# A change to a kernel

A Trainium2 kernel in raw Bass. Each change is traced through the code before it is run; then its result is given, and at the end why.

## The inputs

From the reference program:

~~~python
D_MODEL = 1024
BATCH = 1
SEQ = 512
DEPTH = 1
MEM_LEN = 256
HEAD_DIM = 64
CONV_CH = D_MODEL // 4
ATTN_HEADS = (3 * D_MODEL // 4) // HEAD_DIM
ATTN_WIDTH = ATTN_HEADS * HEAD_DIM
MIX_WIDTH = CONV_CH + ATTN_WIDTH
IN_WIDTH = 2 * CONV_CH + 3 * ATTN_WIDTH
CONV_KERNEL = 31
DILATED_BRANCHES = ((128, 1), (512, 4), (2048, 16))
ROPE_THETA = 10000.0
MEM_HEADS = 4
MEM_HEAD_DIM = D_MODEL // MEM_HEADS
N_GROUPS = 4
EXPERTS_PER_GROUP = 8
N_EXPERTS = N_GROUPS * EXPERTS_PER_GROUP
TOP_K = 2
EXPERT_FF = D_MODEL // 2
DISPATCH_BLOCK = 256
NORM_EPS = 1e-6
LN_EPS = 1e-5
N_HEADS_ATTN = 8
D_ATTN = N_HEADS_ATTN * HEAD_DIM
Q_BLOCK = 128
D_SSM = D_MODEL // 2
SSM_GROUP = 16
N_SSM_GROUPS = D_SSM // SSM_GROUP
SSM_STATE = 64
DT_MIN = 1e-3
DT_MAX = 1e-1
N_EXPERT_GROUPS = 4
N_EXPERTS_2 = N_EXPERT_GROUPS * EXPERTS_PER_GROUP
D_EXPERT = D_MODEL // 4
D_IN_PROJ = 3 * D_ATTN + N_HEADS_ATTN + D_SSM + 2 * D_MODEL
EPS = 1e-6
NEG_INF = -1e30
_drawn_inputs = setup_inputs
def setup_inputs(seed=0):
    out = dict(first_inputs(seed))
    for name, value in second_inputs(seed + 1).items():
        if name != "x":
            out[name + "_2"] = value
    return out
def setup_inputs(seed=0):
    import zlib
    import numpy as np
    out = dict(_drawn_inputs(seed))
    spreads = {}
    factors = {'xattn_norm_g': 4.065,
     'mem_norm_g': 3.891,
     'b_router': 5.224,
     'norm_mix_g_2': 3.472,
     'q_norm_g_2': 8.0,
     'k_norm_g_2': 6.496,
     'ssm_A_re_2': 64.0,
     'ssm_B_re_2': 3.155,
     'ssm_B_im_2': 3.254,
     'b_router_group_2': 28.421,
     'b_router_expert_2': 17.942,
     'b_group': 3.398,
     'norm_ffn_g_2': 5.241}
    for name, (base, spread) in spreads.items():
        noise = np.random.default_rng([zlib.crc32(name.encode()), seed]).standard_normal(out[name].shape)
        drawn = base * np.exp(spread * noise) if base else spread * noise
        out[name] = __import__('jax').numpy.asarray(drawn.astype(out[name].dtype))
    for name, factor in factors.items():
        out[name] = (out[name] * factor).astype(out[name].dtype)
    return out
~~~

## The kernel

This version passes the check below. Parts that the changes do not touch are left out, as marked.

~~~python
import math
from contextlib import ExitStack
import numpy as np
import concourse.bass as bass
from concourse import mybir
P = 128
F32 = mybir.dt.float32
I32 = mybir.dt.int32
ACT = mybir.ActivationFunctionType
ALU = mybir.AluOpType
AX = mybir.AxisListType.X
D = 1024
SEQ = 512
T = SEQ // P
KD = D // P
# ... lines 16 to 23 left out
NE = 32
NG = 4
EG = NE // NG
SLOT = 64
NOV = 16
NPAIR = NE // 2 + NOV // 2
FF1 = 512
FF2 = 256
# ... lines 32 to 38 left out
EXPERT_RING = 6
WORK = 12288
# ... lines 41 to 58 left out
for _name, _w in [
    ("ln_g", CONV), ("ln_b", CONV),
    ("down_g", NG), ("down_e", NE), ("iota_slot", P), ("iota_block", NOV + 1), ("iota_chunk", CH),
    ("first_row", NE), ("over_row", NE), ("over_step", SEQ // SLOT - 1), ("iota_over", NOV),
# ... lines 63 to 66 left out
def split_two_pi():
    c1 = 6.28125
    c2 = float(np.float32(int((TWO_PI - c1) * 2 ** 19)) / np.float32(2 ** 19))
    return c1, c2, TWO_PI - c1 - c2
def shared_semaphores():
    shared = {}
    total = {}
    for tag, tiles in (("n1", 4), ("n4", 2), ("nm", 4), ("n5", 0), ("n6", 0), ("n7", 0), ("n9", 0)):
        names = (("sumsq", tiles), ("var", 1), ("rstd", 1), ("xn", tiles), ("turned", KD))
        if not tiles:
            names = (("sumsq", 2 * T), ("var", T), ("rstd", T), ("xn", T), ("turned", T))
        for what, n in names:
            shared[f"{tag}_{what}"] = (f"norm_{what}", total.get(what, 0))
            total[what] = total.get(what, 0) + n
    counts = {}
    for tag, n in (("a1", HEADS * T), ("n5", 0), ("x5", MEM_HEADS * T), ("n6", 0), ("n7", 0), ("f2", 8 * T), ("n9", 0)):
        if not n:
            for what, family, m in (("added", "masked", T if tag == "n7" else 2 * T), ("xa", "probs", T),
                                    ("hd", "pT", T), ("ha", "out", 1 if tag == "n7" else T)):
                shared[f"{tag}_{what}"] = (f"attn_{family}", counts.get(family, 0))
                counts[family] = counts.get(family, 0) + m
            continue
        for what in ("scores", "masked", "probs", "turned", "pT", "rden", "pv", "out"):
            if tag == "x5" and what in ("masked", "rden"):
                continue
            shared[f"{tag}_{what}"] = (f"attn_{what}", counts.get(what, 0))
            counts[what] = counts.get(what, 0) + (KD if tag == "x5" and what in ("pv", "out") else n)
    for family, tags in (("sum", (("g1", 24), ("m4", 12), ("r3", 8), ("q5", 8), ("r5", 8), ("u", 4), ("glu", 4),
                                  ("fox", 12), ("mx", 32), ("r8", 8))),
                         ("out", (("g1", 24), ("m4", 12), ("fox", 12)))):
        base = 0
        for tag, n in tags:
            shared[f"{tag}_{family}"] = (f"dense_{family}", base)
            base += n
    for what, n in (("gexp", 2), ("gshift", 1), ("hmid", 16 * T), ("logits", T), ("onehot", T), ("ranks", T + 1),
                    ("slots", 3), ("table", 2), ("xinit", 16 * T), ("egate", 1), ("gtab", 1), ("gslot", 1)):
        shared[f"{what}9"] = (f"{what}6", n)
    shared["wr9_in"] = ("wr6_in", 16)
    for g in range(NG):
        shared[f"yadd9_{g}"] = (f"yadd6_{g}", 16 * EG)
    for what, family, first, n in (("lt", "sp_exp", 3, T), ("lsum", "k_done", 4, T), ("rowtok", "sp_ang", 1, 1),
                                   ("planned", "sp_tab", 1, 1)):
        shared[f"{what}6"] = (family, first)
        shared[f"{what}9"] = (family, first + n)
    for what, n in (("up", NE), ("silu", NE), ("hready", NE), ("hturned", NE), ("hTready", NE), ("ysum", NE),
                    ("yready", NE), ("xturned", NE // 2), ("xready", NE // 2)):
# ... lines 113 to 120 stand in the diff
    return shared
SHARED = shared_semaphores()
def recycled_semaphores():
    names = [f"over6_{what}" for what in ("turned", "xready", "up_0", "up_1", "upsum", "silu", "hready", "hturned",
# ... lines 125 to 133 stand in the diff
RECYCLED = recycled_semaphores()
def build(nc, a, out):
    es = ExitStack()
    with es:
        def sb(name, shape, dt=F32):
            return es.enter_context(nc.sbuf_tensor(name, shape, dt))
        sems = {}
        def S(name):
            name = RECYCLED.get(name, name)
            name = SHARED.get(name, (name, 0))[0]
            if name not in sems:
                sems[name] = es.enter_context(nc.semaphore(name))
            return sems[name]
        def since(name):
            return SHARED.get(name, (name, 0))[1]
# ... lines 149 to 157 stand in the diff
        ident = sb("ident", [P, P])
        junk = sb("junk", [P, D])
        junk2 = spare[:, 0:D]
        st = sb("st", [P, 64])
        halves = sb("halves", [P, 16])
# ... lines 163 to 166 left out
        class Area:
            def __init__(self, start=0):
                self.at = start
            def take(self, *shape):
                n = int(np.prod(shape))
                v = work[:, self.at:self.at + n]
                self.at += n
                assert self.at <= WORK, self.at
                if len(shape) == 2:
                    v = v.rearrange("p (a b) -> p a b", a=shape[0])
                if len(shape) == 3:
                    v = v.rearrange("p (a b c) -> p a b c", a=shape[0], b=shape[1])
# ... lines 179 to 219 left out
        place = {}
# ... lines 221 to 261 left out
        def norm_act(tag, src, width, tiles, dst, gain, at=0, eps=EPS):
            for t in range(tiles):
                nc.scalar.activation(junk[:, 0:width], src(t), ACT.Square,
                                     accum_out=st[:, at + t:at + t + 1]).then_inc(S(tag + "_sumsq"), 1)
# ... lines 266 to 271 left out
        def norm_dve(tag, src, width, tiles, mid, dst, gain, at=0, eps=EPS):
# ... lines 273 to 285 left out
        def norm_pool(tag, tiles, at=0):
# ... lines 287 to 337 left out
        def stage1_pe(pe):
# ... lines 339 to 341 left out
            for g in range(16 + 2):
                if g < 16:
# ... lines 344 to 350 left out
                    wv = weight(f"in{f // 4}")
# ... lines 352 to 387 left out
        def stage1_act(act):
            act.wait_ge(S("x_in"), 16)
# ... lines 390 to 397 left out
            act.wait_ge(S("angles"), 1)
            nc.scalar.activation(sin_t, sin_t, ACT.Sin)
            nc.scalar.activation(cos_t, cos_t, ACT.Sin).then_inc(S("sines"), 1)
            for g in range(24):
# ... lines 402 to 417 left out
                else:
# ... lines 419 to 421 left out
                    if g == 17:
                        act.wait_ge(S("conv_turned"), 1)
                        for i in range(2):
                            nc.scalar.copy(ctok[:, 2 * i:2 * i + 2, :],
                                           ps[:, 6 + i, :].rearrange("p (t n) -> p t n", t=2)).then_inc(S("ctok_in"), 1)
                    if g == 20:
                        act.wait_ge(S("ln_done"), 1)
                        nc.scalar.activation(junk2[:, 0:1024], ctok[:, :, :].rearrange("p t n -> p (t n)"),
                                             ACT.Sigmoid).then_inc(S("ln_sig"), 1)
            end_stage("act", act)
        def stage1_dve(dve):
# ... lines 433 to 440 left out
            dve.wait_ge(S("x_in"), 16)
# ... lines 442 to 447 left out
            dve.drain().then_inc(S("angles"), 1)
# ... lines 449 to 491 left out
            dve.wait_ge(S("ctok_in"), 2)
# ... lines 493 to 504 left out
            dve.tensor_tensor(ctok[:, :, :], ctok[:, :, :], rb("ln_b"), ALU.add).then_inc(S("ln_done"), 1)
            dve.wait_ge(S("ln_sig"), 1)
# ... lines 507 to 650 left out
        def mem_act(act):
            act.wait_ge(S("mem_in"), 16)
# ... lines 653 to 664 left out
        def mem_dve(dve):
            dve.wait_ge(S("mem_in"), 16)
# ... lines 667 to 696 left out
        def s5_scalars_act(act):
            nc.scalar.activation(sc[:, 0, :], col("log_dt", 0, SS), ACT.Exp).then_inc(S("sp_exp"), 1)
            act.wait_ge(S("sp_ra"), 1)
# ... lines 700 to 702 left out
            nc.scalar.activation(sc[:, 5:7, :], sc[:, 5:7, :], ACT.Sin).then_inc(S("sp_sin"), 1)
            act.wait_ge(S("sp_tab"), 1)
            nc.scalar.activation(tab_cs, tab_cs, ACT.Sin).then_inc(S("tab_sin"), 1)
        def s5_scalars_dve(dve):
# ... lines 707 to 712 left out
            dve.sem_inc(S("sp_ra"), 1)
# ... lines 714 to 745 left out
            dve.wait_ge(S("sp_sin"), 1)
# ... lines 747 to 886 left out
        def s5_turned_act(act, n):
# ... lines 888 to 891 left out
            nc.scalar.copy(junk[:, PAIR * (n % 2):PAIR * (n % 2) + PAIR], ps[:, 6, :]).then_inc(S("gt_out"), 1)
            act.wait_ge(S("gt_out"), n + 1)
            act.dma_start(Gm[:, PAIR * i:PAIR * i + PAIR], junk[:, PAIR * (n % 2):PAIR * (n % 2) + PAIR]).then_inc(
# ... lines 895 to 902 left out
        def xattn_pe(pe):
# ... lines 904 to 914 left out
            for i in range(NX + 2):
# ... lines 916 to 933 left out
                if 0 <= j < NX:
                    pe.wait_ge(S("x5_norm"), j + 1)
# ... lines 936 to 941 left out
        def xattn_act(act):
# ... lines 943 to 947 left out
            for i in range(NX + 2):
                if i < NX:
                    act.wait_ge(S("x5_max"), i + 1)
# ... lines 951 to 956 left out
                if i >= 2 and (i - 2) % T == T - 1:
                    h = (i - 2) // T
                    for e in range(2):
                        act.wait_ge(S("x5_pv"), since("x5_pv") + 2 * h + e + 1)
                        nc.scalar.copy(hT[:, 2 * h + e, :], ps[:, 4 + e, :]).then_inc(S("x5_out"), 1)
# ... lines 962 to 964 left out
        def xattn_dve(dve):
            end_stage("dve", dve)
            for i in range(NX + 2):
# ... lines 968 to 975 left out
                if i < NX:
                    dve.wait_ge(S("x5_scores"), since("x5_scores") + i + 1)
                    dve.tensor_reduce(nmax[:, i:i + 1], ps[:, i % 2, 0:MEM], AX, ALU.min).then_inc(S("x5_max"), 1)
                    dve.wait_ge(S("x5_probs"), since("x5_probs") + i + 1)
                    link("dve", dve, dve.reciprocal(rden[:, 16 + i:17 + i], den[:, i:i + 1]))
                    dve.tensor_scalar(pr(i)[:, 0:MEM], pr(i)[:, 0:MEM], rden[:, 16 + i:17 + i], None,
                                      ALU.mult).then_inc(S("x5_norm"), 1)
# ... lines 983 to 1002 left out
        RT = work[:, 9728:WORK]
# ... lines 1004 to 1094 left out
        def resnorm_act(r, n, gain, m=None):
# ... lines 1096 to 1111 left out
            for t in range(T):
# ... lines 1113 to 1118 left out
                if m:
                    act.wait_ge(S(f"{n}_xn"), since(f"{n}_xn") + t + 1)
                    act.wait_ge(S(f"{n}_xa"), since(f"{n}_xa") + t + 1)
                    act.dma_start(hmid[t * P:t * P + P, :], xn[:, t, :]).then_inc(S(f"hmid{m}"), 16)
                    if t < 3:
                        act.dma_start(acc(m)[t * P:t * P + P, :], x[:, t, :]).then_inc(S(f"xinit{m}"), 16)
# ... lines 1125 to 1127 left out
            if m:
# ... lines 1129 to 1132 left out
                act.dma_start(acc(m)[3 * P:SEQ, :], x[:, 3, :]).then_inc(S(f"xinit{m}"), 16)
# ... lines 1134 to 1221 left out
        def slots_dve(m):
# ... lines 1223 to 1227 left out
            L(dve.tensor_tensor(tok_of[:, :, :, :].rearrange("p t c e -> p t (c e)"),
                                E12[:, :, :, :].rearrange("p t c e -> p t (c e)"),
                                tokid[:, :].unsqueeze(2).to_broadcast([P, T, 2 * NE]), ALU.mult))
# ... lines 1231 to 1237 stand in the diff
                        S(f"dve_chain"), 1)
                    chain_n["dve"] += 1
                dve.wait_ge(S("dve_chain"), chain_n["dve"])
                L(dve.tensor_reduce(rk[:, t0:t1, :], late[:, t0:t1, :, :], AX, ALU.add))
                dve.tensor_tensor(A64[:, t0:t1, :, :].rearrange("p t c s -> p (t c) s"),
                                  st[:, 40 + 2 * t0:40 + 2 * t1].unsqueeze(2).to_broadcast([P, 2 * n, SLOT]),
                                  row("iota_slot")[:, 0:SLOT].unsqueeze(1).to_broadcast([P, 2 * n, SLOT]),
# ... lines 1245 to 1252 left out
        def gates_pe(m):
            pe = nc.tensor
            pe.wait_ge(S(f"egate{m}"), since(f"egate{m}") + 1)
            for t in range(T):
                for c in range(2):
                    for h in range(2):
# ... lines 1259 to 1282 stand in the diff
                link("dve", dve, i)
            sh = lambda n: [P, 8, n]
            if piece == 0:
# ... lines 1286 to 1292 left out
                L(dve.tensor_copy(late_rank[:, 0:3, :], ps[:, 7, 0:3 * NE].rearrange("p (t e) -> p t e", t=3)))
                L(dve.tensor_copy(late_rank[:, 3, :], ps[:, 4, 0:NE]))
                L(dve.tensor_copy(cnt[:, 0, :], ps[:, 5, 0:NE]))
# ... lines 1296 to 1303 left out
                dve.tensor_tensor(egate, E12[:, :, :, :].rearrange("p t c e -> p (t c) e"),
                                  gates[:, :].unsqueeze(2).to_broadcast(sh(NE)), ALU.mult).then_inc(S(f"egate{m}"), 1)
            elif piece == 1:
                L(dve.memset(cnt[:, 4, :], 1.0))
                L(dve.memset(rowtok[:, NPAIR:NPAIR + 1], SEQ))
                L(dve.memset(rowdst[:, NE + NOV:NE + NOV + 1], 2 * SEQ))
                steps = [P, NE, SEQ // SLOT - 1]
                L(dve.tensor_tensor(over, cnt[:, 0, :].unsqueeze(2).to_broadcast(steps),
                                    row("over_step").unsqueeze(1).to_broadcast(steps), ALU.is_gt))
                L(dve.tensor_reduce(cnt[:, 1, :].unsqueeze(2), over, AX, ALU.add))
                L(dve.tensor_tensor_scan(cnt[:, 2, :], cnt[:, 4, :], cnt[:, 1, :], 0.0, ALU.mult, ALU.add))
                L(dve.tensor_tensor(cnt[:, 3, :], cnt[:, 2, :], cnt[:, 1, :], ALU.subtract))
                L(dve.scalar_tensor_tensor(cnt[:, 3, :], cnt[:, 3, :], float(SLOT), row("over_row"), ALU.mult, ALU.add))
            elif piece == 2:
                full = [P, T, NE]
                L(dve.scalar_tensor_tensor(te, late_rank, float(SLOT), cnt[:, 3, :].unsqueeze(1).to_broadcast(full),
# ... lines 1320 to 1326 stand in the diff
                L(dve.tensor_scalar(dests[:, :, 2], dests[:, :, 0], -float(NE * SLOT), None, ALU.add))
                L(dve.tensor_tensor(Gb, dests[:, :, 2:3].to_broadcast(sh(NOV + 1)),
                                    row("iota_block").unsqueeze(1).to_broadcast(sh(NOV + 1)), ALU.is_ge))
                L(dve.tensor_tensor(Bb, Gb[:, :, 0:NOV], Gb[:, :, 1:NOV + 1], ALU.subtract))
                L(dve.tensor_reduce(dests[:, :, 1:2], Gb[:, :, 1:NOV + 1], AX, ALU.add))
                L(dve.scalar_tensor_tensor(dests[:, :, 3], dests[:, :, 1], -float(SLOT), dests[:, :, 2], ALU.mult, ALU.add))
            elif piece == 3:
                L(dve.tensor_tensor(Ab, dests[:, :, 3:4].to_broadcast(sh(SLOT)),
                                    row("iota_slot")[:, 0:SLOT].unsqueeze(1).to_broadcast(sh(SLOT)), ALU.is_equal))
                for t in range(T):
                    L(dve.tensor_scalar(Rb[:, 2 * t:2 * t + 2, 0:NOV], Bb[:, 2 * t:2 * t + 2, :], tokid[:, t:t + 1], None,
                                        ALU.mult))
                L(dve.tensor_tensor(Rb[:, :, NOV:2 * NOV], Bb, gates[:, :].unsqueeze(2).to_broadcast(sh(NOV)), ALU.mult))
                dve.sem_inc(S(f"slots{m}"), 1)
                bshape = [1, NOV, NE]
                L(dve.tensor_tensor(be_f[0:1, :, :], row("iota_over")[0:1, :].unsqueeze(2).to_broadcast(bshape),
                                    cnt[0:1, 2, :].unsqueeze(1).to_broadcast(bshape), ALU.is_ge))
                L(dve.tensor_reduce(Gb[0:1, 1, 0:NOV].unsqueeze(2), be_f[0:1, :, :], AX, ALU.add))
                L(dve.tensor_scalar(Gb[0:1, 1, 0:NOV], Gb[0:1, 1, 0:NOV], float(NE - 1), None, ALU.min))
                L(dve.tensor_copy(blk_e[0:1, 0:NOV], Gb[0:1, 1, 0:NOV]))
                L(dve.tensor_scalar(cnt[0:1, 5, 0:1], cnt[0:1, 2, NE - 1:NE], 0.5, 0.25, ALU.mult, ALU.add))
                L(dve.tensor_scalar(cnt[0:1, 5, 0:1], cnt[0:1, 5, 0:1], ROUND, None, ALU.add))
                L(dve.tensor_scalar(n_blk[0:1, 0:1], cnt[0:1, 5, 0:1], -ROUND, None, ALU.add))
            else:
                dve.wait_ge(S(f"table{m}"), since(f"table{m}") + 2)
                tab = ps[:, 5, 448:480]
                for h in range(2):
                    r = slice(64 * h, 64 * h + 64)
                    L(dve.tensor_scalar(rowtok[r, NE // 2:NPAIR], tab[r, 0:NOV].rearrange("p (j h) -> p h j", h=2)[:, h, :],
                                        float(SEQ), None, ALU.add))
                L(dve.tensor_scalar(rowdst[:, NE:NE + NOV], tab[:, 0:NOV], 2.0, col("row_half"), ALU.mult, ALU.add))
                L(dve.tensor_copy(gslot[:, NE:NE + NOV], tab[:, NOV:2 * NOV]))
                dve.sem_inc(S(f"planned{m}"), 1)
        def late_pe(m):
            pe = nc.tensor
            pe.wait_ge(S(f"slots{m}"), since(f"slots{m}") + 3)
            for c in range(8):
                for h in range(2):
                    last = nc.tensor.matmul(ps[64 * h:64 * h + 64, 5, 448:480], Ab[:, c, :], Rb[:, c, :], start=c == 0,
                                            stop=c == 7)
            last.then_inc(S(f"table{m}"), 1)
        def moe_route_pool(pool, m, w):
            after_stage(pool, STAGES_TO_MOE1 if m == 6 else STAGES_TO_MOE2)
            pool.dma_start(RT[:, 0:512], w).then_inc(S(f"wr{m}_in"), 16)
            resnorm_pool(f"n{m}")
        xg = work[:, 0:4 * D].rearrange("p (a n) -> p a n", a=4)
        xTb = work[:, 4 * D:6 * D].rearrange("p (a k s) -> p a k s", a=2, k=KD)
        yb = work[:, 6 * D:8 * D].rearrange("p (a n) -> p a n", a=4)
        gb = work[:, 8 * D:8 * D + 512].rearrange("p (a n) -> p a n", a=2)
        hb = work[:, 8 * D + 512:9 * D].rearrange("p (a n) -> p a n", a=2)
        hTb = work[:, 9 * D:9 * D + 512].rearrange("p (a c s) -> p a c s", a=2, c=2)
        turned_x = ps[:, 2:4, :].rearrange("p a (b s) -> p (a b) s", s=P)
        def expert(o):
            return o % NG * EG + o // NG
# ... lines 1381 to 1394 stand in the diff
        def turn_tile(src):
            for k in range(KD):
                last = nc.tensor.transpose(ps[:, 2 + k // 4, (k % 4) * P:(k % 4) * P + P], src[:, k * P:k * P + P],
                                           ident[:, :])
            return last
        def up_matmuls(bank, xT, up, ff):
            hw = ff // 2
            for k in range(KD):
                for hf in range(2):
                    last = nc.tensor.matmul(ps[64 * hf:64 * hf + 64, bank, 0:ff].rearrange("p (w n) -> p w n", w=2),
                                            xT[:, k, :], up[:, :, k * ff + hf * hw:k * ff + hf * hw + hw],
# ... lines 1406 to 1411 left out
        def down_matmuls(bank, hT_, down, ff):
            nch = ff // 2 // P
            for i in range(2 * nch):
                for hf in range(2):
                    last = nc.tensor.matmul(ps[64 * hf:64 * hf + 64, bank, :],
                                            hT_[:, i % nch, 64 * (i // nch):64 * (i // nch) + 64],
                                            down[:, i, hf * 512:hf * 512 + 512],
# ... lines 1419 to 1425 stand in the diff
                if j:
                    n("xready", j)
                turn_tile(xg[:, j % 4, :]).then_inc(S(f"xturned{m}"), 1)
            pe.sem_inc(S(f"over{m}_upsum"), 2)
            pe.sem_inc(S(f"over{m}_ysum"), 2)
            turn(0)
            for i in range(NE + lag):
                if i == 8:
                    late_pe(m)
                if i < NE:
                    g = 2 * (i % places)
                    pe.wait_ge(S(f"w{m}_{g}"), since(f"w{m}_{g}") + 32 * (i // places + 1))
                    n("xready", i // 2 + 1)
                    if i >= 2:
                        n("hready", i - 1)
                    up_matmuls(i % 2, xTb[:, i // 2 % 2, :, 64 * (i % 2):64 * (i % 2) + 64],
                               expert_views(ff, places, i)[0], ff).then_inc(S(f"up{m}"), 1)
                    if i == 0:
                        gates_pe(m)
                    if i % 2 == 0 and i // 2 + 1 < NE // 2:
                        turn(i // 2 + 1)
                j = i - 1
                if 0 <= j < NE:
                    n("hready", j + 1)
                    if j >= 2:
                        n("hTready", j - 1)
                    turn_h(4 + j % 2, hb[:, j % 2, 0:ff // 2], ff).then_inc(S(f"hturned{m}"), 1)
                j = i - lag
                if j >= 0:
                    g = 2 * (j % places) + 1
                    pe.wait_ge(S(f"w{m}_{g}"), since(f"w{m}_{g}") + 16 * (j // places + 1))
                    n("hTready", j + 1)
                    if j >= 2:
                        n("yready", j - 1)
                    if j == 1:
                        n("gslot", 1)
# ... lines 1462 to 1468 stand in the diff
                if i < NE:
                    n("up", i + 1)
                    if i >= 2:
                        n("hready", i - 1)
                    nc.scalar.activation(gb[:, i % 2, 0:hw], ps[:, i % 2, 0:hw], ACT.Silu).then_inc(S(f"silu{m}"), 1)
                if i == 0:
                    n("gtab", 1)
                    nc.scalar.copy(gslot[:, 0:NE], ps[:, 7, 0:NE]).then_inc(S(f"gslot{m}"), 1)
                    n("gslot", 1)
                j = i - lag
                if j >= 0:
                    n("ysum", j + 1)
                    if j >= 4:
                        act.wait_ge(S(f"yadd{m}_{j % 4}"), since(f"yadd{m}_{j % 4}") + 16 * (j // 4))
                    nc.scalar.activation(yb[:, j % 4, :], ps[:, 6 + j % 2, :], ACT.Identity,
                                         scale=gslot[:, expert(j):expert(j) + 1]).then_inc(S(f"yready{m}"), 1)
                    n("yready", j + 1)
                    e = j + places
                    if e < NE:
                        down = expert_views(ff, places, e)[1].rearrange("p (h c) n -> p h (c n)", h=2)
                        act.dma_start(down, w_down[0, expert(e)].rearrange("(h i c) n -> i h (c n)", h=2, c=hw // P)).then_inc(
                            S(f"w{m}_{2 * (e % places) + 1}"), 16)
        def moe_dve(dve, m, ff, gain, places):
            hw = ff // 2
            n = lambda what, v: dve.wait_ge(S(f"{what}{m}"), since(f"{what}{m}") + v)
            g0 = COLS[gain][0]
            def take_x(j):
                n("xturned", j + 1)
                if j >= 2:
                    n("up", 2 * j - 2)
                dve.tensor_tensor(xTb[:, j % 2, :, :], turned_x,
                                  cols[:, g0:g0 + KD].unsqueeze(2).to_broadcast([P, KD, P]), ALU.mult
                                  ).then_inc(S(f"xready{m}"), 1)
            late_dve(m, 0)
            take_x(0)
            for i in range(NE + 1):
                if i in (2, 3, 4):
                    late_dve(m, i - 1)
                if i < NE:
                    n("silu", i + 1)
                    if i >= 2:
                        n("hturned", i - 1)
                    dve.tensor_tensor(hb[:, i % 2, 0:hw], gb[:, i % 2, 0:hw], ps[:, i % 2, hw:ff], ALU.mult).then_inc(
                        S(f"hready{m}"), 1)
                    if i % 2 == 0 and i // 2 + 1 < NE // 2:
                        take_x(i // 2 + 1)
                j = i - 1
                if j >= 0:
                    n("hturned", j + 1)
                    if j == 9:
                        late_dve(m, 4)
                    if j >= 2:
                        n("ysum", j - 1)
                    dve.tensor_copy(hTb[:, j % 2, 0:hw // P, :],
                                    ps[:, 4 + j % 2, 0:hw].rearrange("p (c s) -> p c s", s=P)).then_inc(
                        S(f"hTready{m}"), 1)
        def moe_pool(pool, m):
            pool.wait_ge(S(f"rowtok{m}"), since(f"rowtok{m}") + 1)
            pool.wait_ge(S(f"hmid{m}"), since(f"hmid{m}") + 16 * T)
            def gather(j):
                if j >= 4:
                    pool.wait_ge(S(f"xturned{m}"), since(f"xturned{m}") + j - 3)
                pool.indirect_dma_start(out=xg[:, j % 4, :], out_offset=None, in_=hmid,
                                        in_offset=bass.IndirectOffsetOnAxis(ap=rowtok[:, j:j + 1], axis=0),
                                        bounds_check=SEQ - 1, oob_is_err=False).then_inc(S(f"xg{m}_{j % 4}"), 16)
            for j in range(4):
                gather(j)
            pool.wait_ge(S(f"xinit{m}"), since(f"xinit{m}") + 16 * T)
            for e in range(NE):
# ... lines 1538 to 1543 left out
                if e == NE - 4:
# ... lines 1545 to 1547 left out
                    add_rows(pool, m, rowdst[:, NE + NOV:NE + NOV + 1], yb[:, 0, :]).then_inc(S(f"over{m}_store"), 16)
# ... lines 1549 to 1555 left out
        def over_gather(pool, m, tokens):
            pool.indirect_dma_start(out=xg[:, 0, :], out_offset=None, in_=hmid,
                                    in_offset=bass.IndirectOffsetOnAxis(ap=tokens, axis=0),
                                    bounds_check=SEQ - 1, oob_is_err=False).then_inc(S(f"over{m}_x"), 16)
        def moe_sp(sp, m, wa, wb, wc, ff, places):
            nch = ff // 2 // P
            def load_up(e):
                up = expert_views(ff, places, e)[0]
                for w, dst in ((wa, up[:, 0, :]), (wb, up[:, 1, :])):
                    sp.dma_start(dst, w[0, expert(e)].rearrange("(p k) n -> p (k n)", p=P)).then_inc(
                        S(f"w{m}_{2 * (e % places)}"), 16)
            def load_down(e):
# ... lines 1568 to 1574 stand in the diff
                load_up(1)
                sp.wait_ge(S("w_used0"), since("w_used0") + 15)
                load_down(0)
                sp.wait_ge(S("w_used0"), since("w_used0") + 16)
                load_down(1)
            else:
                sp.wait_ge(S("w_used1"), since("w_used1") + 19)
                for e in range(2):
                    load_up(e)
                    load_down(e)
                sp.wait_ge(S("w_used1"), since("w_used1") + 21)
# ... lines 1586 to 1591 stand in the diff
        def over_pe(pe, m, ff, places):
            pe.wait_ge(S(f"planned{m}"), since(f"planned{m}") + 1)
            pairs = pe.value_load(n_blk[0:1, 0:1], min_val=0, max_val=NOV // 2)
            n = lambda what, v: pe.wait_ge(S(f"{what}{m}"), since(f"{what}{m}") + v)
            with pe.Fori(0, NOV // 2) as i:
                with pe.If(i < pairs):
                    n("xready", NE // 2)
                    pe.wait_ge(S(f"over{m}_x"), i * 16 + 16)
                    turn_tile(xg[:, 0, :]).then_inc(S(f"over{m}_turned"), 1)
                    for p in range(2):
                        b = i * 2 + p
                        n("hready", NE - 1 + p)
                        pe.wait_ge(S(f"over{m}_xready"), i + 1)
                        pe.wait_ge(S(f"over{m}_up_{p}"), i * 32 + 32)
                        up_matmuls(p, xTb[:, 0, :, 64 * p:64 * p + 64], expert_views(ff, places, NE - places + p)[0],
                                   ff).then_inc(S(f"over{m}_upsum"), 1)
                    for p in range(2):
                        b = i * 2 + p
                        n("hTready", NE - 1 + p)
                        pe.wait_ge(S(f"over{m}_hready"), b + 1)
                        turn_h(4 + p, hb[:, p, 0:ff // 2], ff).then_inc(S(f"over{m}_hturned"), 1)
                        n("yready", NE - 1 + p)
                        pe.wait_ge(S(f"over{m}_hTready"), b + 1)
                        pe.wait_ge(S(f"over{m}_down_{p}"), i * 16 + 16)
                        pe.wait_ge(S(f"over{m}_yready"), b + 1)
                        down_matmuls(6 + p, hTb[:, p, :, :], expert_views(ff, places, NE - places + p)[1],
                                     ff).then_inc(S(f"over{m}_ysum"), 1)
            end_stage("pe", pe)
        def over_act(act, m, ff):
            hw = ff // 2
            act.wait_ge(S(f"planned{m}"), since(f"planned{m}") + 1)
            pairs = act.value_load(n_blk[0:1, 0:1], min_val=0, max_val=NOV // 2)
            n = lambda what, v: act.wait_ge(S(f"{what}{m}"), since(f"{what}{m}") + v)
            act.sem_inc(S(f"over{m}_yready"), 2)
            with act.Fori(0, NOV // 2) as i:
# ... lines 1627 to 1705 left out
        def over_sp(sp, m, wa, wb, wc, ff, places):
            nch = ff // 2 // P
            sp.wait_ge(S(f"planned{m}"), since(f"planned{m}") + 1)
            pairs = sp.value_load(n_blk[0:1, 0:1], min_val=0, max_val=NOV // 2)
            n = lambda what, v: sp.wait_ge(S(f"{what}{m}"), since(f"{what}{m}") + v)
            with sp.Fori(0, NOV // 2) as i:
                with sp.If(i < pairs):
                    for p in range(2):
                        b = i * 2 + p
                        up, down = expert_views(ff, places, NE - places + p)
                        e = sp.value_load(blk_e[0:1, bass.ds(b, 1)], min_val=0, max_val=NE - 1)
                        n("up", NE - places + p + 1)
                        sp.wait_ge(S(f"over{m}_upsum"), b + 1)
                        for w, dst in ((wa, up[:, 0, :]), (wb, up[:, 1, :])):
                            sp.dma_start(dst, w[0, bass.ds(e, 1)].rearrange("o (p k) n -> p (o k n)", p=P)).then_inc(
                                S(f"over{m}_up_{p}"), 16)
                        n("ysum", NE - places + p + 1)
                        sp.wait_ge(S(f"over{m}_ysum"), b + 1)
                        sp.dma_start(down.rearrange("p (h c) n -> p h (c n)", h=2),
                                     wc[0, bass.ds(e, 1)].rearrange("o (h i c) n -> i (o h) (c n)", h=2, c=nch)
                                     ).then_inc(S(f"over{m}_down_{p}"), 16)
# ... lines 1727 to 1755 left out
        def entry_act(act):
# ... lines 1757 to 1761 left out
            def scale(t):
                act.wait_ge(S("n7_rstd"), since("n7_rstd") + t + 1)
                nc.scalar.activation(xn[:, t, 512:D], x[:, t, 512:D], ACT.Identity, scale=qn(t)).then_inc(S("n7_xa"), 1)
# ... lines 1765 to 1778 left out
        def entry_dve(dve):
            def L(i):
                link("dve", dve, i)
            def gained(t):
                dve.wait_ge(S(f"xback_{t}"), 16)
                dve.tensor_tensor(x[:, t, :], xn[:, t, :], final_g, ALU.mult).then_inc(S("n7_added"), 1)
            def variances(t):
                w1, w2 = st[:, 8 + 2 * t:9 + 2 * t], st[:, 9 + 2 * t:10 + 2 * t]
# ... lines 1787 to 1790 left out
                dve.tensor_scalar(w2, st[:, 4 + t:5 + t], 1.0 / D, st[:, 16 + t:17 + t], ALU.mult, ALU.add).then_inc(
                    S("n7_var"), 1)
            def scale(t):
                dve.wait_ge(S("n7_rstd"), since("n7_rstd") + t + 1)
                dve.tensor_scalar(xn[:, t, 0:512], x[:, t, 0:512], qn(t), None, ALU.mult).then_inc(S("n7_xn"), 1)
# ... lines 1796 to 1819 left out
        def s5_pe(pe):
# ... lines 1821 to 1833 left out
            accumulate(ps[0:H2, 4, :], [(wfv[:, k, :], hT[:, k, :]) for k in range(KD)]).then_inc(S("f_sum"), 1)
# ... lines 1835 to 1904 left out
        def s5_dve(dve):
# ... lines 1906 to 1908 left out
            dve.memset(Xs[:, :, :, 0:1], 0.0).then_inc(S("x_zero"), 1)
# ... lines 1910 to 1913 left out
            dve.wait_ge(S("x_zero"), 1)
# ... lines 1915 to 2020 left out
        def fox_in_act(act):
# ... lines 2022 to 2026 left out
            for g in range(12):
                act.wait_ge(S("fox_sum"), since("fox_sum") + g + 1)
                if g < 8:
                    if g >= 2:
                        act.wait_ge(S("fox_ss"), g - 1)
                    nc.scalar.activation(junk[:, (g % 2) * 512:(g % 2) * 512 + 512], ps[:, g, :], ACT.Square).then_inc(
# ... lines 2033 to 2180 left out
        def mix2_pe(pe):
            for f in range(KD):
                c, i = f // 4, f % 4
                for b, (nm, src, kt) in enumerate((("ga", hT, KD), ("gs", hT, KD), ("pa", oT, 4), ("ps", ysT, 4))):
# ... lines 2185 to 2226 left out
        def _(sp):
            sp.dma_start(x[:, :, :], a["x"][0].rearrange("(t p) n -> p t n", p=P)).then_inc(S("x_in"), 16)
            for dst, src in ((cols[:, :], a["cols"]), (rows[:, :], a["rows"].to_broadcast([P, NROW])),
                             (ident[:, :], a["ident"]), (mask1[:, :], a["mask1"]),
                             (tri[:, :], a["tri"]), (tokid[:, :], a["tokid"]),
# ... lines 2232 to 2241 stand in the diff
            for b in range(2):
                sp.wait_ge(S(f"g_out{b}"), 16 * SS // 2)
# ... lines 2244 to 2251 stand in the diff
            stage1_pe(pe)
            attn1_pe(pe)
            mem_pe(pe)
            mix_pe(pe)
            resnorm_pe("r3", "n5", lambda k: hT[:, k, :], ["w_out0", "w_out1"], 0)
# ... lines 2257 to 2264 stand in the diff
            entry_pe(pe)
            s5_pe(pe)
            glu_pe(pe)
            fox_in_pe(pe)
            fox_pe(pe)
# ... lines 2270 to 2277 stand in the diff
            act.dma_start(memx, a["mem"][0].rearrange("(t p) n -> p t n", p=P)).then_inc(S("mem_in"), 16)
            attn1_act(act)
            mem_act(act)
            norm_act("nm", o1, AW, T, lambda k: hT[:, k, :], mix_gain)
            end_stage("act", act)
# ... lines 2283 to 2289 stand in the diff
            glu_act(act)
            fox_in_act(act)
# ... lines 2292 to 2298 stand in the diff
            stage1_dve(dve)
            attn1_dve(dve)
            mem_dve(dve)
            norm_dve("nm", o1, AW, T, o1, lambda k: hT[:, k, :], mix_gain)
            end_stage("dve", dve)
            resnorm_dve("r3", "n5", "xattn_g")
# ... lines 2305 to 2311 stand in the diff
            glu_dve(dve)
            fox_in_dve(dve)
            fox_dve(dve)
# ... lines 2315 to 2321 stand in the diff
            pool.dma_start(wfv, a["w_in_2"][0][:, 1536:1544].rearrange("(k p) n -> p k n", p=P)).then_inc(S("wf_in"), 16)
            stage1_pool(pool)
            s5_matrices_pool(pool)
# ... lines 2325 to 2333 left out
def columns(v, n):
    return np.asarray(v, np.float32).reshape(n, P).T
def host_arrays(i):
    f = lambda n: np.asarray(i[n])
    cols = np.zeros((P, NCOL), np.float32)
# ... lines 2339 to 2343 left out
    put("moe_g", f("moe_norm_g")[0].reshape(P, KD))
# ... lines 2345 to 2349 left out
    put("ffn2_g", f("norm_ffn_g_2")[0].reshape(P, KD))
    put("qn_g", np.tile(f("q_norm_g_2")[0], 2).reshape(P, 1))
    put("kn_g", np.tile(f("k_norm_g_2")[0], 2).reshape(P, 1))
# ... lines 2353 to 2355 left out
    put("log_dt", columns(np.repeat(f("ssm_log_dt_2")[0], 64), SS))
    cols[0:H2, COLS["forget_b"][0]] = f("b_forget_2")[0]
    half = np.arange(P) % 32
    put("inv_freq", (1.0 / (10000.0 ** (half.astype(np.float32) * np.float32(2.0 / 64)))).astype(np.float32).reshape(P, 1))
    put("eye32", np.tile(np.eye(32, dtype=np.float32), (4, 1)))
    put("row_half", (2 * SEQ + (np.arange(P) >= SLOT)).astype(np.float32).reshape(P, 1))
    put("sum36", np.tile(np.eye(64, NG + NE, dtype=np.float32), (2, 1)))
    routers = {}
    for i_, (g, r) in enumerate((("group", "router"), ("router_group_2", "router_expert_2"))):
        cols[0:NG + NE, COLS[f"route_c{i_ + 1}"][0]] = np.concatenate([f(f"b_{g}")[0], f(f"b_{r}")[0]])
        padded = np.zeros((D, 64), np.float32)
# ... lines 2367 to 2369 left out
    rows = np.zeros((1, NROW), np.float32)
# ... lines 2371 to 2416 left out
~~~

## The check

Each version is built for the chip and then run in the instruction-level simulator with its race detector on. The run must end, and the outputs must be finite and agree with the reference within bounds. A version can fail by a data race, a semaphore race, a deadlock, NaN or inf, wrong values, a read of memory that it has not written, or a refusal by the build. The simulator fills memory that was never written with NaN and refuses most reads of bytes that still belong to an earlier tile.

## Change 1, to the kernel above

~~~diff
--- before.py
+++ after.py
@@ -113,8 +113,8 @@
         shared[f"{what}9"] = (f"{what}6", n)
     for q in range(4):
         shared[f"xg9_{q}"] = (f"xg6_{q}", 16 * NE // 2 // 4)
-    for i in range(4):
-        shared[f"w9_{i}"] = (f"w6_{i}", (16 if i % 2 else 32) * NE // 2)
+    for i in range(6):
+        shared[f"w9_{i}"] = (f"w6_{i}", (16 if i % 2 else 32) * len(range(i // 2, NE, 3)))
     for slot in range(RING):
         shared[f"w_landed1_{slot}"] = (f"w_landed0_{slot}", 16 * 16 // RING)
     shared["w_used1"] = ("w_used0", 16)
@@ -125,9 +125,9 @@
                                           "hTready", "down_0", "down_1", "ysum", "yready", "tokcol", "added")]
     taken = {name.replace("over6", "over9"): name for name in names}
     later = ("u_out", "f_out", "u_turned", "ut_act", "ut_dve", "v_sum", "s5_rot", "x_ready", "y_sum", "yst_out", "yt_sum",
-             "x_zero")
+             "x_zero", "w9_6", "w9_7", "w9_8", "w9_9", "w9_10", "w9_11")
     earlier = ("raw_ready", "rot_c_ready", "swapped", "swap_used", "rotated", "conv_tap", "conv_turned", "conv_done",
-               "ctok_in", "ln_done", "ln_sig", "angles")
+               "ctok_in", "ln_done", "ln_sig", "angles", "x_in", "mem_in", "sp_ra", "sp_sin", "x5_max", "x5_norm")
     assert len(later) == len(earlier)
     taken.update(zip(later, earlier))
     return taken
@@ -149,9 +149,10 @@
         ps = es.enter_context(nc.psum_tensor("ps", [P, 8, 512], F32))
         ring = sb("ring", [P, EXPERT_RING, KD * 512])
         spare = ring[:, RING:EXPERT_RING, :].rearrange("p a n -> p (a n)")
-        x = sb("x", [P, T, D])
-        hT = sb("hT", [P, KD, SEQ])
-        xn = sb("xn", [P, T, D])
+        kept = sb("kept", [P, 3 * T * D])
+        x = kept[:, 0:T * D].rearrange("p (t n) -> p t n", t=T)
+        hT = kept[:, T * D:2 * T * D].rearrange("p (k n) -> p k n", k=KD)
+        xn = kept[:, 2 * T * D:3 * T * D].rearrange("p (t n) -> p t n", t=T)
         work = sb("work", [P, WORK])
         cols = sb("cols", [P, NCOL])
         rows = sb("rows", [P, NROW])
@@ -1231,7 +1232,7 @@
             for t0, t1 in ((0, 3), (3, 4)):
                 n = t1 - t0
                 dve.wait_ge(S(f"ranks{m}"), since(f"ranks{m}") + t1)
-                late = hl(0, T, 2, NE)
+                late = hl(junk, 0, T, 2, NE)
                 rank = (ps[:, 7, 0:3 * NE] if t0 == 0 else ps[:, 4, 0:NE]).rearrange("p (t e) -> p t e", t=n)
                 for c in range(2):
                     dve.tensor_tensor(late[:, t0:t1, c, :], E12[:, t0:t1, c, :], rank, ALU.mult).then_inc(
@@ -1259,24 +1260,24 @@
                         last = nc.tensor.matmul(ps[64 * h:64 * h + 64, 7, 0:NE], A64[:, t, c, :], egate[:, 2 * t + c, :],
                                                 start=t == 0 and c == 0, stop=t == 3 and c == 1)
             last.then_inc(S(f"gtab{m}"), 1)
-        def hl(at, *shape):
-            v = hT[:, 2:KD, :].rearrange("p k n -> p (k n)")[:, at:at + int(np.prod(shape))]
+        def hl(base, at, *shape):
+            v = base[:, at:at + int(np.prod(shape))]
             if len(shape) == 2:
                 v = v.rearrange("p (a b) -> p a b", a=shape[0])
             if len(shape) == 3:
                 v = v.rearrange("p (a b c) -> p a b c", a=shape[0], b=shape[1])
             return v
-        late_rank = hl(256, T, NE)
-        egate = hl(384, 8, NE)
-        cnt = hl(640, 8, NE)
-        over = hl(896, NE, SEQ // SLOT - 1)
-        dests = hl(1120, 8, 4)
-        Gb = hl(1152, 8, NOV + 1)
-        Bb = hl(1288, 8, NOV)
-        Rb = hl(1416, 8, 2 * NOV)
-        Ab = hl(1672, 8, SLOT)
-        be_f = hl(2200, NOV, NE)
-        te = hl(2712, T, NE)
+        late_rank = hl(RT, 0, T, NE)
+        egate = hl(RT, 128, 8, NE)
+        cnt = hl(RT, 384, 8, NE)
+        Bb = hl(RT, 640, 8, NOV)
+        over = hl(RT, 1024, NE, SEQ // SLOT - 1)
+        Gb = hl(RT, 1248, 8, NOV + 1)
+        Rb = hl(RT, 1408, 8, 2 * NOV)
+        te = hl(RT, 1664, T, NE)
+        dests = hl(RT, 1792, 8, 4)
+        Ab = hl(junk, 0, 8, SLOT)
+        be_f = hl(junk, 512, NOV, NE)
         def late_dve(m, piece):
             dve = nc.vector
             def L(i):
@@ -1320,7 +1321,7 @@
                                            ALU.is_ge, ALU.mult))
                 L(dve.tensor_tensor(te, te, late_rank, ALU.add))
                 L(dve.tensor_tensor(te, te, row("first_row").unsqueeze(1).to_broadcast(full), ALU.add))
-                pick = hl(0, T, 2, NE)
+                pick = hl(junk, 0, T, 2, NE)
                 L(dve.tensor_tensor(pick, E12[:, :, :, :], te.unsqueeze(2).to_broadcast([P, T, 2, NE]), ALU.mult))
                 dv = dests[:, :, 0].rearrange("p (t c) -> p t c", c=2)
                 L(dve.tensor_reduce(dv, pick, AX, ALU.add))
@@ -1381,14 +1382,20 @@
         def step(eng):
             eng.sem_inc(S("steps"), 1)
         def expert_views(ff, places, e):
-            if places == 2:
-                up, down = (ring[:, 0:2, :], ring[:, 2, :]) if e % 2 == 0 else (ring[:, 4:6, :], ring[:, 3, :])
+            place = e % places
+            if places == 3 and place < 2:
+                up, down = (ring[:, 4:6, :], ring[:, 3, :]) if place else (ring[:, 0:2, :], ring[:, 2, :])
             else:
-                size = EXPERT_RING * KD * 512 // places
-                at = (e + 2) % places * size
-                wv = ring[:, :, :].rearrange("p a n -> p (a n)")[:, at:at + size]
-                up = wv[:, 0:2 * KD * ff].rearrange("p (w n) -> p w n", w=2)
-                down = wv[:, 2 * KD * ff:size]
+                size = 3 * KD * ff
+                in_ring = places * 2 // 3
+                if place < in_ring:
+                    at = (place + 2) % in_ring * size
+                    wv = ring[:, :, :].rearrange("p a n -> p (a n)")[:, at:at + size]
+                    up, down = wv[:, 0:2 * KD * ff], wv[:, 2 * KD * ff:size]
+                else:
+                    at = (place - in_ring) * size
+                    up, down = kept[:, at + size - 2 * KD * ff:at + size], kept[:, at:at + size - 2 * KD * ff]
+                up = up.rearrange("p (w n) -> p w n", w=2)
             return up, down.rearrange("p (c n) -> p c n", n=D)
         def by_chunk(v, ff):
             return v.rearrange("p (i c) -> p c i", c=ff // 2 // P)
@@ -1419,7 +1426,7 @@
                                             start=i == 0, stop=i == 2 * nch - 1)
             return last
         def moe_pe(pe, m, ff, places):
-            lag = 1 if places == 2 else 2
+            lag = 1 if ff == FF1 else 2
             n = lambda what, v: pe.wait_ge(S(f"{what}{m}"), since(f"{what}{m}") + v)
             def turn(j):
                 pe.wait_ge(S(f"xg{m}_{j % 4}"), since(f"xg{m}_{j % 4}") + 16 * (j // 4 + 1))
@@ -1462,7 +1469,7 @@
                     down_matmuls(6 + j % 2, hTb[:, j % 2, :, :], expert_views(ff, places, j)[1], ff).then_inc(
                         S(f"ysum{m}"), 1)
         def moe_act(act, m, ff, places, w_down):
-            lag = 1 if places == 2 else 2
+            lag = 1 if ff == FF1 else 2
             hw = ff // 2
             n = lambda what, v: act.wait_ge(S(f"{what}{m}"), since(f"{what}{m}") + v)
             for i in range(NE + lag):
@@ -1568,7 +1575,7 @@
                 down = expert_views(ff, places, e)[1].rearrange("p (h c) n -> p h (c n)", h=2)
                 sp.dma_start(down, wc[0, expert(e)].rearrange("(h i c) n -> i h (c n)", h=2, c=nch)).then_inc(
                     S(f"w{m}_{2 * (e % places) + 1}"), 16)
-            if places == 2:
+            if places == 3:
                 sp.wait_ge(S("w_used0"), since("w_used0") + 14)
                 load_up(0)
                 sp.wait_ge(S("x5_pv"), since("x5_pv") + KD)
@@ -1586,6 +1593,12 @@
                 for e in range(2, 4):
                     load_up(e)
                     load_down(e)
+            sp.wait_ge(S(f"xg{m}_0"), since(f"xg{m}_0") + 16)
+            for e in range(places * 2 // 3, places):
+                load_up(e)
+                if e == places * 2 // 3:
+                    sp.wait_ge(S(f"xinit{m}"), since(f"xinit{m}") + 16 * T)
+                load_down(e)
             for e in range(places, NE):
                 sp.wait_ge(S(f"up{m}"), since(f"up{m}") + e - places + 1)
                 load_up(e)
@@ -2232,10 +2245,10 @@
                              (posi[:, :], a["positions"].unsqueeze(0).to_broadcast([P, SEQ]))):
                 sp.dma_start(dst, src).then_inc(S("par_in"), 16)
             load_part(sp, False)
-            moe_sp(sp, 6, a["w1"], a["w3"], a["w2"], FF1, 2)
+            moe_sp(sp, 6, a["w1"], a["w3"], a["w2"], FF1, 3)
             sp.wait_ge(S("planned6"), since("planned6") + 1)
             sp.dma_start(final_g, a["final_norm_g"].unsqueeze(0).to_broadcast([P, D])).then_inc(S("fg_in"), 16)
-            over_sp(sp, 6, a["w1"], a["w3"], a["w2"], FF1, 2)
+            over_sp(sp, 6, a["w1"], a["w3"], a["w2"], FF1, 3)
             sp.wait_ge(S("pool_over"), 1)
             for t in range(T):
                 sp.dma_start(xn[:, t, :], hres[t * P:t * P + P, :]).then_inc(S(f"xback_{t}"), 16)
@@ -2244,8 +2257,8 @@
                 sp.wait_ge(S(f"h_out{b}"), 16 * SS // 4)
             sp.wait_ge(S("t_out"), 16 * STEPS)
             load_part(sp, True)
-            moe_sp(sp, 9, a["w_expert_gate_2"], a["w_expert_up_2"], a["w_expert_down_2"], FF2, 4)
-            over_sp(sp, 9, a["w_expert_gate_2"], a["w_expert_up_2"], a["w_expert_down_2"], FF2, 4)
+            moe_sp(sp, 9, a["w_expert_gate_2"], a["w_expert_up_2"], a["w_expert_down_2"], FF2, 6)
+            over_sp(sp, 9, a["w_expert_gate_2"], a["w_expert_up_2"], a["w_expert_down_2"], FF2, 6)
         @block.tensor
         def _(pe):
             pe.wait_ge(S("par_in"), 16 * 7)
@@ -2257,8 +2270,8 @@
             xattn_pe(pe)
             resnorm_pe("r5", "n6", lambda k: hT[:, k, :], ["w_xo0", "w_xo1"], 0, 6)
             ranks_pe(6)
-            moe_pe(pe, 6, FF1, 2)
-            over_pe(pe, 6, FF1, 2)
+            moe_pe(pe, 6, FF1, 3)
+            over_pe(pe, 6, FF1, 3)
             pe.wait_ge(S("pool_over"), 1)
             for name in sorted(RECYCLED.values()):
                 pe.sem_clear(S(name))
@@ -2270,8 +2283,8 @@
             mix2_pe(pe)
             resnorm_pe("r8", "n9", lambda k: mixT[:, k, :], ["w_out_20", "w_out_21"], 1, 9)
             ranks_pe(9)
-            moe_pe(pe, 9, FF2, 4)
-            over_pe(pe, 9, FF2, 4)
+            moe_pe(pe, 9, FF2, 6)
+            over_pe(pe, 9, FF2, 6)
         @block.scalar
         def _(act):
             stage1_act(act)
@@ -2283,7 +2296,7 @@
             resnorm_act("r3", "n5", "xattn_g")
             xattn_act(act)
             resnorm_act("r5", "n6", "moe_g", 6)
-            moe_act(act, 6, FF1, 2, a["w2"])
+            moe_act(act, 6, FF1, 3, a["w2"])
             over_act(act, 6, FF1)
             entry_act(act)
             s5_act(act)
@@ -2292,7 +2305,7 @@
             fox_act(act)
             mix2_act(act)
             resnorm_act("r8", "n9", "ffn2_g", 9)
-            moe_act(act, 9, FF2, 4, a["w_expert_down_2"])
+            moe_act(act, 9, FF2, 6, a["w_expert_down_2"])
             over_act(act, 9, FF2)
         @block.vector
         def _(dve):
@@ -2305,7 +2318,7 @@
             xattn_dve(dve)
             resnorm_dve("r5", "n6", "moe_g", 6)
             slots_dve(6)
-            moe_dve(dve, 6, FF1, "moe_g", 2)
+            moe_dve(dve, 6, FF1, "moe_g", 3)
             over_dve(dve, 6, FF1, "moe_g")
             entry_dve(dve)
             s5_dve(dve)
@@ -2315,7 +2328,7 @@
             mix2_dve(dve)
             resnorm_dve("r8", "n9", "ffn2_g", 9)
             slots_dve(9)
-            moe_dve(dve, 9, FF2, "ffn2_g", 4)
+            moe_dve(dve, 9, FF2, "ffn2_g", 6)
             over_dve(dve, 9, FF2, "ffn2_g")
         @block.gpsimd
         def _(pool):
~~~

### Trace

1. The hunks, in order.
 - `shared_semaphores`: the `w9_i` bases go from four to six, with new counts.
 - `recycled_semaphores`: `w9_6`..`w9_11` take over `x_in, mem_in, sp_ra, sp_sin, x5_max, x5_norm`.
 - `build`: `x`, `hT`, `xn` become views of one `kept` of 12288 floats.
 - `slots_dve`: `late` moves to `junk`.
 - `hl` and its users move from `hT` to `RT` and `junk`.
 - `late_dve` piece 2: `pick` moves to `junk`.
 - `expert_views`: places 3 and 6, the extra third lying in `kept`.
 - `moe_pe`/`moe_act`: `lag` is chosen by `ff`.
 - `moe_sp`: branch on `places == 3`, plus a new block that loads the places in `kept`.
 - The callers pass 3 and 6.

2. Semaphore bases. In layer 6, place p serves `len(range(p, 32, 3))` experts: 11, 11 and 10. The up semaphore gets 32 for each, the down semaphore 16. That gives 352/176, 352/176 and 320/160, which is what `32 * (i // places + 1)` reaches at the last trip (i=31: place 1, 32*11=352). The overflow pass uses `over6_up_p` and adds nothing here. The bases agree.

3. Recycling. `later` grows from 12 to 18 names and `earlier` from 12 to 18, so the assert holds. `w9_6` has no entry in `SHARED`, so `since` is 0, which suits the clear by `pe.sem_clear`. Are all six old waits over before the clear? `x_in` and `mem_in` are waited for in stage 1 and the memory stage. `x5_max` and `x5_norm` are waited for in `xattn_act` and `xattn_pe`. `sp_ra` and `sp_sin` belong to the scalars whose `sp_exp` is shared with `lt6` at base 3, so they come before routing. The clear stands behind `pool_over`. No wait that is shown remains open. Two names, `w6_4` and `w6_5`, are new. The semaphore total cannot be formed from the printed lines.

4. Storage of `kept`. `x` is floats 0..4095, `hT` is 4096..8191 and `xn` is 8192..12287. The total is the same as the three former tensors, so there is no growth.

5. Scratch in `RT`, which is 2560 floats wide. `late_rank` is 0..127, `egate` 128..383, `cnt` 384..639, `Bb` 640..767, `over` 1024..1247, `Gb` 1248..1383, `Rb` 1408..1663, `te` 1664..1791 and `dests` 1792..1823. None overlap each other. The router weights in `RT[:, 0:512]` are read for the logits, and the ranks that piece 0 copies come after these. Where `E12`, `A64` and `tok_of` lie is left out, and so is `final_g`; these stay unresolved.

6. Scratch in `junk`, 1024 floats. `late` and `pick` use 0..255, `Ab` 0..511, `be_f` 512..1023. `pick` is reduced in piece 2 before piece 3 writes `Ab`, and each goes through `L`. `late_pe` reads `Ab` after `slots` reaches 3. The printed lines show no other use of `junk` in this window.

7. `expert_views` for layer 6, `ff`=512. Places 0 and 1 keep the old ring views. Place 2 has `size` = 3*8*512 = 12288, `in_ring` = 2 and `at` = 0. Then `up` = `kept[:, 4096:12288]`, which is `hT` and `xn`, and `down` = `kept[:, 0:4096]`, which is exactly `x`.

8. The first loads of layer 6. Expert 2: `sp.wait_ge(S(f"xg{m}_0"), ... + 16)`, then `load_up(2)`. Is `xn` free? Gather 0 stands behind `pool.wait_ge(S(f"hmid{m}"), ... + 16 * T)`, so the four stores of `xn` have landed. Is `hT` free? Gather 0 also stands behind `rowtok`, which follows the ranks and logits made from the normed rows. After that comes `xinit` at 64, then `load_down(2)` over `x`. The only part that touches `x` waits for `xinit`. Layer 6 closes.

9. Middle and end of layer 6. For e=3, SP waits for `up` at 1 and refills place 0. For e=31 it waits for `up` at 29, which covers expert 28 in place 1. On ACT, j=0 loads the down weights of expert 3 after `ysum` 1. In the overflow, NE-places+p is 29 and 30, places 2 and 0. SP waits for `up` 30 and 31 and for `ysum` 30 and 31. The views on PE use the same indices. This is consistent. `xn` is refilled from `hres` only after `pool_over`.

10. `expert_views` for layer 9, `ff`=256. `size` = 3*8*256 = 6144 and `in_ring` = 4. Places 0..3 take `at` = (place+2)%4*6144 in the ring, whose 24576 floats they fill exactly. Place 4 has `at` = 0: `down` = `kept[:, 0:2048]`, `up` = `kept[:, 2048:6144]`. Place 5 has `at` = 6144: `down` = 6144..8191, `up` = 8192..12287. All bounds hold.

11. The first loads of layer 9 in `kept`. The loop is `for e in range(4, 6)`. At e=4 the order is `load_up(e)`, then `sp.wait_ge(S(f"xinit{m}"), ... + 16 * T)`, then `load_down(e)`. Does `load_up(4)` touch `x`? Its range 2048..6143 contains 2048..4095, which is `x[:, 2, :]` and `x[:, 3, :]`. Unlike layer 6, the up half is not clear of `x`.

12. Who still reads those bytes? `act.dma_start(acc(m)[t * P:t * P + P, :], x[:, t, :])` for t=2 and `act.dma_start(acc(m)[3 * P:SEQ, :], x[:, 3, :])` for t=3, both signalled only by `xinit9`. Does the wait on `xg9_0` imply them? Its base is 64, so it waits for 80, the first gather of layer 9. In `moe_pool` that gather follows only `rowtok` and `hmid`; `pool.wait_ge(S(f"xinit{m}"), ...)` comes after `for j in range(4): gather(j)`. So `xg9_0` carries no `xinit9` completion.

13. Could the queue order cover it? `xinit` is issued from ACT and `load_up` from SP. The Trainium skill's DMA page says that nothing orders DMAs across the 16 engines and that the completion semaphore is the ordering an author has. The store of tile 3 is issued last, after left-out lines. Whatever these wait for precedes its issue and cannot signal its completion. The earlier waits for the ring places in layer 9, `w_used1` at 19 and 21, count weight use and carry no `xinit9` either. The wait that would cover it comes one statement after the DMA has been issued.

14. Remaining places. `load_up(5)` and `load_down(5)` follow the `xinit` wait. `load_down(4)` over `x[:, 0:2]` follows it too. For deadlock: gather 0 needs no expert weights, and ACT issues `xinit` in `resnorm_act` before `moe_act`, so the SP waits can be met. `lag` stays 1 for 512 and 2 for 256, as before.

15. Weighing. The ordering gap of steps 11 to 13 exists on every schedule, since no chain links the completion of the reads of `x[:, 2:4]` to the SP write. The placements and semaphore total left open in steps 3 and 5 are only possible faults. Layer 6 should run clean, and the race detector should then report the write by `load_up(4)` in layer 9 against the `xinit9` reads of `x`. The forecast is a data race.

Verdict before the run: it fails with a data race (chance of passing: 7 in 100).

### Result

The version failed with a data race.

~~~text
RaceCondition: Single-core race (core 0)
WRITE(kept) without proper synchronization with prior op READ(kept) that updates xinit6 to 128, but this WRITE only waited on xinit6 >= 112. Both are SDMA packets (numbered per (queue, engine) ring, over the whole run, in the order their producers registered them): prior is packets on HWDGE queue of Activation (qActDynamicHW) engines 0,1,2,3,4,5,6,7,8,9,10,11,12,13,14,15 (#72 on engine 0); current is packets on HWDGE queue of SP (qSPDynamicHW) engines 0,1,2,3,4,5,6,7,8,9,10,11,12,13,14,15 (#136 on engine 0): different DMA queues, and nothing but a waited semaphore orders packets across queues. [cut]
Prior Instruction I-7807 : ACT DMACopy out=[dt.float32@out_set+393216:[[1024, 128], [1, 1024]]] in=[dt.float32@kept_set+3072:[[12288, 128], [1, 1024]]] queue=qActDynamicHW mode=Copy oob_is_err=True cce_op=AluOpType.bypass single_packet=False ant_dge_precooked=True  update:S[xinit6]+=16
Current Instruction I-337 :  SP DMACopy wait:S[xg6_0]>=80 out=[dt.float32@kept_set+2048:[[12288, 128], [1, 2048]]] in=[dt.float32@in_w_expert_gate_2_set+262144:[[2048, 128], [1, 2048]]] queue=qSPDynamicHW mode=Copy oob_is_err=True cce_op=AluOpType.bypass single_packet=False ant_dge_precooked=True  update:S[sp_ra]+=16
~~~

## Trying a fix

Step 11 found it: I-337 is `load_up(4)`, writing floats 2048..4095 of `kept` after `xg6_0` >= 80, while I-7807 reads `x[:, 3, :]`, floats 3072..4095, and takes `xinit6` to 128. Only 112 was covered. Layer 9 needs the full `xinit` wait before that load.

~~~diff
--- before.py
+++ after.py
@@ -1595,4 +1595,6 @@
                     load_down(e)
             sp.wait_ge(S(f"xg{m}_0"), since(f"xg{m}_0") + 16)
+            if ff == FF2:
+                sp.wait_ge(S(f"xinit{m}"), since(f"xinit{m}") + 16 * T)
             for e in range(places * 2 // 3, places):
                 load_up(e)
~~~

The base of `xinit9` is 64, so SP now waits for 128 before any write into `kept` in layer 9, which covers all four reads of `x`. Layer 6 keeps its order, since its up half starts at float 4096. ACT issues these stores before `moe_act`, so no cycle is seen. The left-out readers of `hT`, the scratch in `RT` and `junk`, and the recycled counts of layer 9 could still hide a second fault; passing is more likely. Chance of passing: 80 in 100.

The patched version passed the check.

The run confirms that the earlier `xinit9` wait removes the race; the patched version was not run on a chip. The patch cures the fault. It gives up the overlap of `load_up(4)` with the last `xinit9` store, even for its half in `hT`, and makes the loop's own wait redundant in layer 9.

## Why change 1 failed

The rule is that a DMA may overwrite bytes only when it is ordered after every read of them. Across queues this order comes only from a semaphore wait that implies those reads are over, such as a wait for the completion of the stores that make them. Before the change expert weights went only into `ring`, while `x` was a tensor of its own, so no weight load needed `xinit`.

A chip would be exposed too (not run): weights could enter the accumulator's last rows.

The trace in hindsight. Steps 11 to 13 decided it: the up half of place 4 covers `x[:, 2:4]`, and the wait stands one statement late. Step 15's "no chain links the completion of the reads of `x[:, 2:4]`" is false for `x[:, 2, :]`: the message shows the write ordered after 112 = 64 + 48, three of the four stores, though it does not say through which wait. The printed lines hold one chain for that read. ACT issues the `hmid` store of tile 3 after the `xinit` store of tile 2 on the same queue, within one ring a later packet's write comes after an earlier packet's read, and gather 0 waits for all four `hmid` stores. So the wait on `xg9_0` does imply that the read of `x[:, 2, :]` is over, which steps 12 and 13 missed. Step 13's argument about the last store holds. Step 3's recycling shows in the message: I-337 updates `sp_ra`, the name given to `w9_8`. Steps 3 and 5 left the semaphore total and the places of `E12` and `final_g` open; the patched version keeps both as they were and passes.

To carry over. When weight buffers are laid over live activations, compute each destination's range for every size and place that shares the loader, and check that the order before each DMA covers every read of that range, since a half that is clear of it in one layer may not be in the other.
